# A change to a kernel

A Trainium2 kernel in raw Bass. Each change is traced through the code before it is run; then its result is given, and at the end why.

## The inputs

From the reference program:

~~~python
D_MODEL = 1024
BATCH = 1
SEQ = 256
DEPTH = 2
DEC_BATCH = 8
DEC_SEQ = 8
PAST_LEN = 2048
PAGE_SIZE = 128
D_MIX = 2 * D_MODEL
HG_WIDTH = D_MIX // 2
HG_KDIM = 128
HG_HEADS = HG_WIDTH // HG_KDIM
HG_VDIM = HG_WIDTH // HG_HEADS
HG_CHUNK = 32
LB_FLOOR = 1e-30
M_DINNER = D_MIX - HG_WIDTH
M_HEADDIM = 64
M_HEADS = M_DINNER // M_HEADDIM
M_DSTATE = 128
M_GROUPS = 2
CONV_W = 4
CONV_DIM = M_DINNER + 2 * M_GROUPS * M_DSTATE
M_CHUNK = 64
DT_MIN = 0.001
DT_MAX = 0.1
D_FF = 2816
EPS = 1e-6
PROJ_SIZES = (HG_HEADS * HG_KDIM, HG_HEADS * HG_KDIM, HG_HEADS * HG_VDIM, HG_HEADS * HG_VDIM, M_DINNER, CONV_DIM, M_HEADS)
D_PROJ = sum(PROJ_SIZES)
PROJ_SPLITS = tuple(int(s) for s in np.cumsum(PROJ_SIZES)[:-1])
kernel_name = "hymba_hgrn2_mamba2_macaron_step"
_drawn_inputs = setup_inputs
def setup_inputs(seed: int = 0) -> dict:
    key = jax.random.key(seed)
    ks = jax.random.split(key, 24)
    f32 = jnp.float32
    def nrm(k, shape, fan):
        return jax.random.normal(k, shape, f32) * (fan ** -0.5)
    def gauss(k, shape, s=1.0):
        return jax.random.normal(k, shape, f32) * s
    dt = jnp.exp(jax.random.uniform(ks[9], (DEPTH, M_HEADS), f32) * (math.log(DT_MAX) - math.log(DT_MIN)) + math.log(DT_MIN))
    return {
        "x_prompt": gauss(ks[0], (BATCH, SEQ, D_MODEL)),
        "x_sample": gauss(ks[1], (DEC_BATCH, DEC_SEQ, D_MODEL)),
        "state_hgrn": gauss(ks[2], (DEPTH, DEC_BATCH, HG_HEADS, HG_KDIM, HG_VDIM), 0.5),
        "state_ssm": gauss(ks[3], (DEPTH, DEC_BATCH, M_HEADS, M_HEADDIM, M_DSTATE), 0.5),
        "state_conv": gauss(ks[4], (DEPTH, DEC_BATCH, CONV_W - 1, CONV_DIM)),
        "w_in": nrm(ks[5], (DEPTH, D_MODEL, D_PROJ), D_MODEL),
        "hg_lb_logits": gauss(ks[6], (DEPTH, HG_HEADS * HG_KDIM)),
        "conv_w": nrm(ks[7], (DEPTH, CONV_W, CONV_DIM), CONV_W),
        "conv_b": gauss(ks[8], (DEPTH, CONV_DIM), 0.02),
        "dt_bias": dt + jnp.log(-jnp.expm1(-dt)),
        "a_log": jnp.log(jax.random.uniform(ks[10], (DEPTH, M_HEADS), f32, minval=1.0, maxval=16.0)),
        "d_skip": 1.0 + gauss(ks[11], (DEPTH, M_HEADS), 0.1),
        "hg_norm_w": 1.0 + gauss(ks[12], (DEPTH, HG_WIDTH), 0.05),
        "ssm_norm_w": 1.0 + gauss(ks[13], (DEPTH, M_DINNER), 0.05),
        "w_out": nrm(ks[14], (DEPTH, D_MIX, D_MODEL), D_MIX),
        "ffn1_w_gate": nrm(ks[15], (DEPTH, D_MODEL, D_FF), D_MODEL),
        "ffn1_w_up": nrm(ks[16], (DEPTH, D_MODEL, D_FF), D_MODEL),
        "ffn1_w_down": nrm(ks[17], (DEPTH, D_FF, D_MODEL), D_FF),
        "ffn2_w_gate": nrm(ks[18], (DEPTH, D_MODEL, D_FF), D_MODEL),
        "ffn2_w_up": nrm(ks[19], (DEPTH, D_MODEL, D_FF), D_MODEL),
        "ffn2_w_down": nrm(ks[20], (DEPTH, D_FF, D_MODEL), D_FF),
        "norm_gain": 1.0 + gauss(ks[21], (DEPTH, 6, D_MODEL), 0.05),
    }
def setup_inputs(seed=0):
    import zlib
    import numpy as np
    out = dict(_drawn_inputs(seed))
    spreads = {}
    factors = {}
    for name, (base, spread) in spreads.items():
        noise = np.random.default_rng([zlib.crc32(name.encode()), seed]).standard_normal(out[name].shape)
        drawn = base * np.exp(spread * noise) if base else spread * noise
        out[name] = __import__('jax').numpy.asarray(drawn.astype(out[name].dtype))
    for name, factor in factors.items():
        out[name] = (out[name] * factor).astype(out[name].dtype)
    return out
~~~

## The kernel

This version passes the check below. Parts that the changes do not touch are left out, as marked.

~~~python
from contextlib import ExitStack
import concourse.bass as bass
from concourse import mybir
F32 = mybir.dt.float32
F32R = mybir.dt.float32r
I32 = mybir.dt.int32
U8 = mybir.dt.uint8
ACT = mybir.ActivationFunctionType
ALU = mybir.AluOpType
ds = bass.ds
P = 128
LAYERS = 2
D = 1024
DT_ = D // P
SEQ = 256
NB, SL = 8, 8
NS = NB * SL
T = SEQ + NS
FF = 2816
FT = FF // P
KD = 128
HH_ = 8
HG = 4
MH, HD = 16, 64
PAIRS = MH // 2
CT = 12
CW = 4
PADP = CW - 1 + SEQ
PADS = CW - 1 + SL
XBW = PADP + NB * PADS
# ... lines 31 to 36 left out
UNIT = 2048
# ... lines 38 to 48 left out
C_GAIN, C_HGN, C_SSN, C_CB, C_CW, C_LBF, C_OML, C_DSK, C_DTB, C_A, C_END = (
    0, 48, 56, 64, 76, 124, 132, 140, 148, 164, 180)
NROW_A = 84
TILES = ((0, 128), (128, 128), (256, 64))
TURNS = (0, 2, 1)
SPARE = ((0, 0, 192), (1, 192, 128))
ROWS = ((slice(0, 128), slice(0, 2)), (slice(0, 64), slice(2, 3)))
class Signal:
    def __init__(self, ctx, nc, name, per_layer, before=0):
        self.sem = ctx.enter_context(nc.semaphore(name))
        self.per_layer, self.before = per_layer, before
    def after(self, l, n):
        return l * self.per_layer + (n + self.before)
# ... lines 62 to 64 left out
def build(nc, a, o, ctx):
    base = (nc.sbuf_base + 31) // 32 * 32
    top = nc.sbuf_usable_end
    def place(name, shape, dtype, at):
        size = 4 if dtype in (F32, F32R, I32) else 1
        n = size
        for s in shape[1:]:
            n *= s
        assert at + n <= top, (name, at + n, top)
        return nc.alloc_sbuf_tensor_at(name, shape, dtype, offset=at), (at + n + 31) // 32 * 32
    at = base
    X, at = place("X", [P, DT_, T], F32, at)
    at_xh = at
    XH, at = place("XH", [P, DT_, T], F32R, at)
    at_xl = at
    XL, at = place("XL", [P, DT_, T], F32R, at)
    at_hh = at
    HH, at = place("HH", [P, FT, T], F32R, at)
    at_hl = at
    HL, at = place("HL", [P, FT, T], F32R, at)
    RAW, at = place("RAW", [P, 2, UNIT], F32, at)
    WH, at = place("WH", [P, 2, UNIT], F32R, at)
    WL, at = place("WL", [P, 2, UNIT], F32R, at)
    IDENT, at = place("IDENT", [P, P], F32, at)
    ONES, at = place("ONES", [P, P], F32, at)
    TRI, at = place("TRI", [P, P], F32, at)
# ... lines 91 to 96 stand in the diff
    SEL, at = place("SEL", [P, HG, P], F32, at)
    PALL, at = place("PALL", [P, LAYERS, C_END], F32, at)
    PAR, at = place("PAR", [P, C_END], F32, at)
    EPST, at = place("EPST", [P, 1], F32, at)
    FREE, at = place("FREE", [P, 1], F32, at)
    FREEV, at = place("FREEV", [P, 1], F32, at)
    ROOT, at = place("ROOT", [P, T], F32, at)
    RINV, at = place("RINV", [P, T], F32, at)
    WDT, at = place("WDT", [P, DT_, MH], F32, at)
    DTT, at = place("DTT", [P, 3, MH], F32, at)
    DTW, at = place("DTW", [P, 5, 3, MH], F32, at)
    AT, at = place("AT", [P, 3, MH], F32, at)
    REM, at = place("REM", [P, 4, MH], F32, at)
    CUMS, at = place("CUMS", [P, 3, MH], F32, at)
    arena = at
# ... lines 112 to 120 left out
    IBK, e = place("IBK", [NS, NB], I32, e)
    FB, e = place("FB", [NS, 2, NB], F32, e)
# ... lines 123 to 147 left out
    ASM, e = place("ASM", [NS, HG, NS], F32, e)
    VTOK, e = place("VTOK", [P, 3, HG * KD], F32, e)
    KTOK, e = place("KTOK", [P, 3, HG * KD], F32, e)
    VM, e = place("VM", [NS, NB, KD], F32, e)
    tail = 16 * T * 4
    SIN0, e0 = place("SIN0", [P, NB, KD], F32, at_hh + tail)
    SIN1, e1 = place("SIN1", [P, NB, KD], F32, at_hl + tail)
# ... lines 155 to 161 left out
    XC, e = place("XC", [P, CT, T], F32, e)
    Z, _ = place("Z", [P, PAIRS, T], F32, at_hl + 8 * T * 4)
    at_dtx = e
    DTX, e = place("DTX", [P, 3, MH * HD], F32, e)
    BTOK, e = place("BTOK", [P, 3, 2 * P], F32, e)
    GM, em = place("GM", [P, 3, 2, P], F32, at_hh + tail + NB * KD * 4)
    assert em <= at_hl
    CROW, ec = place("CROW", [NB * 3 * 4, CT * P // 4], F32, at_hh + tail + (NB + HG) * KD * 4)
    assert ec <= at_hl
    CS, e2 = place("CS", [P, CT, 27], F32, at_acc)
    SIN2, e6 = place("SIN2", [P, NB, KD], F32, at_acc)
    WXB, e6 = place("WXB", [P, MH * HD], F32, e6)
    assert e6 <= at_acc + 2 * 4 * XBW * 4
    SIN = (SIN0, SIN1, SIN2)
    HSIN2 = [place(f"HSIN2{g}", [P, NB, KD], F32, at_hh + (4, 12)[g] * T * 4)[0] for g in range(2)]
    HSIN = [(SIN0, SIN1, s) for s in HSIN2]
    CO, _ = place("CO", [27, CT * P], F32, at_hh + 8 * T * 4)
    WX, e3 = place("WX", [P, 3, MH * HD], F32, at_xb)
    HT1, e3 = place("HT1", [P, MH * HD], F32, e3)
# ... lines 181 to 193 stand in the diff
    def gain(i, k):
        return PAR[:, C_GAIN + 8 * i + k:C_GAIN + 8 * i + k + 1]
    def col(c):
        return PAR[:, c:c + 1]
    def sig(name, per_layer=0, before=0):
        return Signal(ctx, nc, name, per_layer, before)
# ... lines 200 to 250 left out
    hs_in = tuple(sig(f"hs_in{s}", 2 * 16 * n) for s, n in enumerate(SLOT_HEADS))
    hs_stored = tuple(sig(f"hs_stored{s}", 2 * 16 * n, 16) for s, n in enumerate(SLOT_HEADS))
# ... lines 253 to 291 left out
    wx_ready = sig("wx_ready", 4)
    bmk_ready = sig("bmk_ready", 2)
    ht1p_ready = sig("ht1p_ready", 1)
    ht1_ready = sig("ht1_ready", 1)
    span_ready = sig("span_ready", 2 * PAIRS)
    seg_ready = sig("seg_ready", PAIRS)
    e_ready = sig("e_ready", 4 * PAIRS)
    st_ready = sig("st_ready", 2 * PAIRS)
    ms_in = tuple(sig(f"ms_in{s}", 16 * n) for s, n in enumerate((3, 3, 2)))
    ms_stored = tuple(sig(f"ms_stored{s}", 16 * n, 16) for s, n in enumerate((3, 3, 2)))
# ... lines 302 to 310 stand in the diff
    ssm_new = sig("ssm_new", PAIRS)
    sp_stored = (sig("sp_stored0", 4 * 16, 16), sig("sp_stored1", 4 * 16, 16))
    yz_ready = sig("yz_ready", 2)
    sqs_ready = sig("sqs_ready", 2)
    sstat_ready = sig("sstat_ready", 1)
    sroot_ready = sig("sroot_ready", 2)
    srinv_ready = sig("srinv_ready", 1)
    ysn_ready = sig("ysn_ready", PAIRS)
# ... lines 319 to 329 left out
    def _(sp):
        sp.dma_start(XROW[:, 0:2, :], a["x_prompt"][0].rearrange("(n p) d -> p n d", p=P)).then_inc(x_rows_in.sem, 16)
        sp.dma_start(XROW[0:NS, 2, :], a["x_sample"].rearrange("b t d -> (b t) d")).then_inc(x_rows_in.sem, 16)
        with nc.allow_non_contiguous_dma("small parameter rows"):
# ... lines 334 to 342 left out
            for hh in range(2):
                for l in range(LAYERS):
                    src = a["d_skip"].rearrange("l (i h) -> h l i", h=2)[hh:hh + 1, l, :]
                    sp.dma_start(PALL[64 * hh:64 * hh + 64, l, C_DSK:C_DSK + PAIRS],
                                 src.broadcast_to([64, PAIRS])).then_inc(params_in.sem, 16)
            for name, c in (("dt_bias", C_DTB), ("a_log", C_A)):
                src = a[name].rearrange("(o l) h -> o l h", o=1)
                sp.dma_start(PALL[:, :, c:c + MH], src.broadcast_to([P, LAYERS, MH])).then_inc(params_in.sem, 16)
# ... lines 351 to 373 left out
        def ssm_states_out(l, i):
            sp.wait_ge(spn_ready.sem, spn_ready.after(l, i + 1))
            sp.dma_start(o["ssm_prompt"][ds(l, 1), 0, 2 * i:2 * i + 2].rearrange("o h p n -> (o h p) n"),
                         SP[:, i % 2, :]).then_inc(sp_stored[i % 2].sem, 16)
            sp.wait_ge(ssm_new.sem, ssm_new.after(l, i + 1))
            sp.dma_start(o["ssm_sample"][ds(l, 1), :, 2 * i:2 * i + 2].rearrange("o b h p n -> (h p) (o b) n"),
                         SIN[i % 3][:]).then_inc(ms_stored[i % 3].sem, 16)
        for l in range(LAYERS):
            ffn(l, U_UP1, U_DOWN1, "ffn1_w_gate", "ffn1_w_up", "ffn1_w_down")
            for g in range(2):
                for c, c0 in enumerate((COL_F, COL_Q, COL_V, COL_GO)):
# ... lines 385 to 399 left out
            for i in range(PAIRS):
                ssm_states_out(l, i)
                if i + 3 < PAIRS:
# ... lines 403 to 407 left out
        for n in range(3):
            sp.wait_ge(yout_ready.sem, n + 1)
            dst = (o["y_prompt"][0][n * P:(n + 1) * P, :] if n < 2 else o["y_sample"].rearrange("b t d -> (b t) d"))
            sp.dma_start(dst, YROW[0:TILES[n][1], n, :]).then_inc(y_stored.sem, 16)
        sp.wait_ge(y_stored.sem, 48)
    @block.gpsimd
    def _(pool):
        nc.gpsimd.iota(IT[:], pattern=[[1, P]], base=0, channel_multiplier=0).then_inc(iota_done.sem, 1)
        nc.gpsimd.iota(IS[:], pattern=[[0, P]], base=0, channel_multiplier=1).then_inc(iota_done.sem, 1)
        nc.gpsimd.iota(IBK[:], pattern=[[-SL, NB]], base=0, channel_multiplier=1).then_inc(iota_done.sem, 1)
        def blocked(src, n):
            return (src.rearrange("p (o v) -> p o v", o=1).broadcast_to([NS, NB, n]),
                    BLK[:].rearrange("p (b o) -> p b o", o=1).broadcast_to([NS, NB, n]))
        def hgrn(l, g):
# ... lines 422 to 426 left out
            one = ONES[:, 0:1].rearrange("p (a b) -> p a b", a=1).broadcast_to([P, HG, T])
# ... lines 428 to 430 left out
            for h in range(HG):
# ... lines 432 to 436 left out
                nc.gpsimd.tensor_tensor(VM[:], *blocked(VTOK[0:NS, 2, h * KD:(h + 1) * KD], KD),
# ... lines 438 to 442 left out
                nc.gpsimd.tensor_tensor(
                    s[:], s[:],
                    PROJ[g][0][:, h, SEQ + SL - 1:T:SL].rearrange("p (b o) -> p b o", o=1).broadcast_to([P, NB, KD]),
                    ALU.mult).then_inc(decayed.sem, 1)
        def blocked_keys(g):
            nc.gpsimd.tensor_tensor(
                BMK[:], BTOK[0:NS, 2, g * P:(g + 1) * P].rearrange("p (o v) -> p o v", o=1).broadcast_to([NS, NB // 2, P]),
                BLK4[:].rearrange("p (b o) -> p b o", o=1).broadcast_to([NS, NB // 2, P]), ALU.mult).then_inc(bmk_ready.sem, 1)
        def mamba(l):
            pool.wait_ge(xc_ready.sem, xc_ready.after(l, 6))
            nc.gpsimd.tensor_tensor(CS[:, :, 0:3], XB[:, :, SEQ:PADP],
                                    ONES[:, 0:1].rearrange("p (a b) -> p a b", a=1).broadcast_to([P, CT, 3]),
                                    ALU.mult).then_inc(cs_ready.sem, 1)
            nc.gpsimd.tensor_copy(
                CS[:, :, 3:27].rearrange("p c (b j) -> p c b j", j=3),
                XB[:, :, PADP:].rearrange("p c (b j) -> p c b j", j=PADS)[:, :, :, SL:]).then_inc(cs_ready.sem, 1)
            pool.wait_ge(rem_ready.sem, rem_ready.after(l, 3))
            pool.wait_ge(cs_ready.sem, cs_ready.after(l, 2))
            for j, n in enumerate(TURNS):
                tn = TILES[n][1]
                pool.wait_ge(dtx_ready.sem, dtx_ready.after(l, j + 1))
                nc.gpsimd.tensor_tensor(
                    WX[0:tn, n, :].rearrange("p (h d) -> p h d", d=HD),
                    DTX[0:tn, n, :].rearrange("p (h d) -> p h d", d=HD),
                    REM[0:tn, n, :].rearrange("p (h o) -> p h o", o=1).broadcast_to([tn, MH, HD]),
                    ALU.mult).then_inc(wx_ready.sem, 1)
# ... lines 469 to 474 stand in the diff
                pool.wait_ge(hts_turned.sem, hts_turned.after(l, i + 1))
                pool.wait_ge(e_ready.sem, e_ready.after(l, 4 * i + 4))
# ... lines 477 to 483 stand in the diff
                    blocked_keys(1)
        def ffn(l, f):
            def pair(j, par):
                pool.wait_ge(sg_ready.sem, sg_ready.after(l, j) + 1)
                nc.gpsimd.tensor_tensor(SR[:, par], SG[:, par],
                                        RINV[:].rearrange("p (o t) -> p o t", o=1).broadcast_to([P, 2, T]),
# ... lines 490 to 501 left out
    def _(act):
        def copy(out, in_, scale=1.0):
            return nc.scalar.activation(out, in_, ACT.Copy, scale=scale)
        def split_hi(l, u):
# ... lines 506 to 508 left out
            copy(WH[:, slot, :], RAW[:, slot, :]).then_inc(hi_ready.sem, 1)
# ... lines 510 to 512 left out
        for n, (t0, tn) in enumerate(TILES):
            act.wait_ge(x_turned.sem, n + 1)
            copy(X[:, :, t0:t0 + tn],
                 PS[:, 2 * n:2 * n + 2, :].rearrange("p b (k t) -> p (b k) t", t=P)[:, :, 0:tn]).then_inc(x_ready.sem, 1)
        act.wait_ge(lb_step.sem, 3)
        nc.scalar.activation(LBW[:, 3:5], LBW[:, 3:5], ACT.Exp).then_inc(lb_exp.sem, 1)
        nc.scalar.activation(PALL[:, :, C_A:C_A + MH], PALL[:, :, C_A:C_A + MH], ACT.Exp).then_inc(lb_exp.sem, 1)
        for s in (s2_stored, *hs_stored, *ms_stored, *sp_stored):
            copy(FREE[:], EPST[:]).then_inc(s.sem, 16)
            act.wait_ge(s.sem, 16)
        def high(l, i, c):
            act.wait_ge(xn_ready.sem, xn_ready.after(l, 8 * i + 2 * c + 2))
            copy(XH[:, 2 * c:2 * c + 2], XN[:, 2 * c:2 * c + 2]).then_inc(xh_ready.sem, 1)
# ... lines 526 to 539 left out
        def post_norm(l, i, last_unit):
            act.wait_ge(unit_done.sem, unit_done.after(l, last_unit + 1))
            for c in range(4):
                copy(MS[:, 2 * c:2 * c + 2], PS[:, 2 * c:2 * c + 2, 0:T]).then_inc(ms_ready.sem, 1)
# ... lines 544 to 547 left out
        def ffn(l, f, up, down):
            def pair(j, par, gate, up_):
# ... lines 550 to 555 left out
                copy(HH[:, ds(j * 2 - 22 * f, 2), :], HF[:, par]).then_inc(hh_ready.sem, 1)
# ... lines 557 to 565 left out
            copy(HH[:, 20:22, :], HF[:, 0]).then_inc(hh_ready.sem, 1)
# ... lines 567 to 578 left out
        def projected(l, g, c):
# ... lines 580 to 589 left out
            elif c < 4:
                copy(qf[:, h], ps, QSCALE).then_inc(q_ready.sem, 1)
            elif c < 6:
                copy(vf[:, h], ps).then_inc(v_ready.sem, 1)
            else:
                nc.scalar.activation(go[:, h], ps, ACT.Silu).then_inc(go_ready.sem, 1)
        def conv_input(l, j):
# ... lines 597 to 601 left out
            copy(XB[:, 2 * j:2 * j + 2, CW - 1:PADP], PS[:, 6:8, 0:SEQ]).then_inc(xb_ready.sem, 1)
            copy(XB[:, 2 * j:2 * j + 2, PADP:].rearrange("p c (b j) -> p c b j", j=PADS)[:, :, :, CW - 1:],
                 PS[:, 6:8, SEQ:T].rearrange("p c (b j) -> p c b j", j=SL)).then_inc(xb_ready.sem, 1)
        def values(l, g):
            for j, n in enumerate(TURNS):
                tn = TILES[n][1]
                act.wait_ge(vturn_ready.sem, vturn_ready.after(l, g * 3 + j + 1))
                copy(VTOK[0:tn, n, :], PS[0:tn, 4 + j % 2, :]).then_inc(vtok_ready.sem, 1)
        def newest_tap(l, q):
# ... lines 611 to 614 left out
            for c in range(4):
                k = 4 * q + c
                nc.scalar.activation(ACC[:, q % 2, c, 0:CVW], XB[:, k, CW - 1:XBW], ACT.Identity, bias=col(C_CB + k),
                                     scale=col(C_CW + 3 * CT + k)).then_inc(acc_ready.sem, 1)
        def conv_silu(l, q):
            act.wait_ge(tap_ready.sem, tap_ready.after(l, 12 * q + 12))
            nc.scalar.activation(XC[:, 4 * q:4 * q + 4, 0:SEQ], ACC[:, q % 2, :, 0:SEQ], ACT.Silu).then_inc(xc_ready.sem, 1)
            nc.scalar.activation(
                XC[:, 4 * q:4 * q + 4, SEQ:].rearrange("p c (b j) -> p c b j", j=SL),
                ACC[:, q % 2, :, PADP:].rearrange("p c (b j) -> p c b j", j=PADS)[:, :, :, 0:SL], ACT.Silu).then_inc(xc_ready.sem, 1)
# ... lines 625 to 630 left out
        def hgrn(l, g):
# ... lines 632 to 641 left out
            if g == 1:
                act.wait_ge(cturn_ready.sem, cturn_ready.after(l, 1))
                for c in range(3):
                    copy(XB[:, c::3, PADP:].rearrange("p q (b j) -> p q b j", j=PADS)[:, :, :, 0:CW - 1],
                         PS[:, 5, c * 96:(c + 1) * 96].rearrange("p (b j q) -> p q b j", b=NB, q=4)).then_inc(pads_ready.sem, 1)
            for j, n in enumerate(TURNS):
                tn = TILES[n][1]
                act.wait_ge(kturn_ready.sem, kturn_ready.after(l, g * 3 + j + 1))
                copy(KTOK[0:tn, n, :], PS[0:tn, j % 2, :]).then_inc(ktok_ready.sem, 1)
# ... lines 651 to 653 left out
            copy(S1[:], PS[:, 4, :].rearrange("p (h v) -> p h v", v=KD)).then_inc(s1_ready.sem, 1)
# ... lines 655 to 678 left out
            copy(HH[:, 4 * g:4 * g + 4, :], SQO[:]).then_inc(ohh_ready.sem, 1)
        def softplus(l):
            for f in range(2):
                for r, n in ROWS:
                    if f == 0:
                        act.wait_ge(dt_step.sem, dt_step.after(l, 4))
                        nc.scalar.activation(DTW[r, 2, n], DTW[r, 1, n], ACT.Exp).then_inc(dt_exp.sem, 1)
# ... lines 686 to 688 left out
        def mamba(l):
# ... lines 690 to 693 left out
            gate(l, 2)
            act.wait_ge(xc_ready.sem, xc_ready.after(l, 2))
            newest_tap(l, 2)
            conv_silu(l, 1)
            gate(l, 3)
            act.wait_ge(remp_ready.sem, remp_ready.after(l, 1))
# ... lines 700 to 705 stand in the diff
                copy(CUMS[r, n], PS[r, 1, 64:112].rearrange("p (n h) -> p n h", h=MH)[:, n]).then_inc(cum_ready.sem, 1)
            def decays(i):
                act.wait_ge(span_ready.sem, span_ready.after(l, 2 * i + 1))
                nc.scalar.activation(ST[:, i % 2].rearrange("p n h t -> p (n h t)"), ST[:, i % 2].rearrange("p n h t -> p (n h t)"), ACT.Exp
                                     ).then_inc(e_ready.sem, 1)
                act.wait_ge(span_ready.sem, span_ready.after(l, 2 * i + 2))
# ... lines 712 to 722 stand in the diff
                tn = TILES[n][1]
                act.wait_ge(xturn_ready.sem, xturn_ready.after(l, j + 1))
                copy(BTOK[0:tn, n, :], PS[0:tn, 5 if j == 1 else 2, 0:2 * P]).then_inc(btok_ready.sem, 1)
            act.wait_ge(ht1p_ready.sem, ht1p_ready.after(l, 1))
            copy(HT1[:].rearrange("p (g c) -> p g c", g=2), PS[:, 0:2, :]).then_inc(ht1_ready.sem, 1)
            act.wait_ge(csturn_ready.sem, csturn_ready.after(l, 1))
            copy(CO[:].rearrange("p (b c) -> p b c", b=3), PS[0:27, 5:8, :]).then_inc(co_ready.sem, 1)
# ... lines 730 to 742 stand in the diff
            split_hi(l, unit(U_OUT + 2))
            split_hi(l, unit(U_OUT + 3))
            act.wait_ge(sstat_ready.sem, sstat_ready.after(l, 1))
            for b, t, n in SPARE:
                nc.scalar.activation(SQS[:, 0:2, t:t + n], PS[:, b:8:4, T:T + n], ACT.Sqrt, bias=EPST[:], scale=2.0 / D
                                     ).then_inc(sroot_ready.sem, 1)
            act.wait_ge(co_stored.sem, co_stored.after(l, 32))
            for c in range(4):
                act.wait_ge(ysn_ready.sem, ysn_ready.after(l, 2 * c + 2))
                copy(HH[:, 8 + 2 * c:10 + 2 * c, :], Z[:, 2 * c:2 * c + 2]).then_inc(yh_ready.sem, 1)
            for s in ms_stored + sp_stored:
# ... lines 754 to 759 left out
        for l in range(LAYERS):
            act.dma_start(WDT[:], a["w_in"][ds(l, 1), :, COL_DT:COL_DT + MH].rearrange("o (k p) h -> p (o k) h", p=P)
# ... lines 762 to 781 left out
        for n, (t0, tn) in enumerate(TILES):
            act.wait_ge(yout_turned.sem, n + 1)
            copy(YROW[0:tn, n, :].rearrange("p (b c) -> p b c", b=2), PS[0:tn, 2 * n:2 * n + 2, :]).then_inc(yout_ready.sem, 1)
    @block.vector
    def _(dve):
        V = nc.vector
# ... lines 788 to 794 left out
            for n in range(2):
                V.memset(FREEV[:], 0.0).then_inc(s.sem, 1)
                dve.wait_ge(s.sem, n + 1)
        V.memset(FREEV[:], 0.0).then_inc(ohg_ready.sem, 1)
        dve.wait_ge(ohg_ready.sem, 1)
# ... lines 800 to 805 stand in the diff
        dve.wait_ge(const_step.sem, 4)
        V.tensor_copy(FIX[:], IX[:]).then_inc(const_step.sem, 1)
        V.tensor_scalar(IDENT[:], FIT[:], 0.0, None, ALU.is_equal).then_inc(const_step.sem, 1)
        V.tensor_scalar(TRI[:], FIT[:], 0.0, None, ALU.is_ge).then_inc(const_step.sem, 1)
        V.tensor_scalar(USTR[:], FIT[:], 0.0, None, ALU.is_lt).then_inc(const_step.sem, 1)
        dve.wait_ge(const_step.sem, 8)
        V.scalar_tensor_tensor(TRI8[:], FIX[0:NS, 0:NS], 8.0, TRI[0:NS, 0:NS], ALU.is_lt, ALU.mult).then_inc(const_step.sem, 1)
# ... lines 813 to 818 stand in the diff
        V.tensor_copy(MASK[:, 0], IDENT[:]).then_inc(const_step.sem, 1)
        V.tensor_tensor(MASK[:, 1:8], FGE[:, 0:7], FGE[:, 1:8], ALU.subtract).then_inc(const_step.sem, 1)
        V.tensor_scalar(FB[:, 0], IBK[:], 0.0, None, ALU.is_ge).then_inc(const_step.sem, 1)
        V.tensor_scalar(FB[:, 1], IBK[:], float(SL), None, ALU.is_ge).then_inc(const_step.sem, 1)
        for h in range(HG):
            V.tensor_scalar(SEL[:, h], IS[:], 32.0 * h, None, ALU.is_equal).then_inc(const_step.sem, 1)
        dve.wait_ge(const_step.sem, 23 + HG)
        for h in range(2):
            r, c = slice(32 * h, 32 * h + 32), slice(4 * h, 4 * h + 4)
# ... lines 828 to 843 left out
        V.tensor_tensor(LBW[:, 5], LBW[:, 3], LBW[:, 4], ALU.add).then_inc(lb_step.sem, 1)
# ... lines 845 to 850 left out
        V.tensor_tensor(LBW[:, 5], LBW[:, 3], LBW[:, 4], ALU.add).then_inc(lb_step.sem, 1)
# ... lines 852 to 856 left out
        V.tensor_scalar(PALL[:, :, C_OML:C_OML + 8], LBW[:, 0:2], -1.0, 1.0, ALU.mult, ALU.add).then_inc(lb_step.sem, 1)
        V.tensor_scalar(PALL[:, :, C_A:C_A + MH], PALL[:, :, C_A:C_A + MH], -1.0, None, ALU.mult).then_inc(lb_step.sem, 1)
# ... lines 859 to 885 left out
        def post_norm(l, i, last_unit, then=None):
# ... lines 887 to 894 left out
            def add(c):
                dve.wait_ge(scaled_ready.sem, scaled_ready.after(l, 8 * i + 2 * c + 2))
                V.tensor_tensor(X[:, 2 * c:2 * c + 2], X[:, 2 * c:2 * c + 2], MS[:, 2 * c:2 * c + 2], ALU.add).then_inc(x_ready.sem, 1)
# ... lines 898 to 906 left out
        def ffn(l, f, up, down):
            def pair(j, par, hl, gate, up_):
# ... lines 909 to 911 left out
                V.tensor_tensor(SG[:, par], PS[:, 4 * par:4 * par + 2, 0:T],
                                RINV[:].rearrange("p (o t) -> p o t", o=1).broadcast_to([P, 2, T]), ALU.mult).then_inc(gr_ready.sem, 1)
# ... lines 914 to 947 left out
        def decays(l, g):
            pre, kf = PROJ[g][0:2]
            dve.wait_ge(fsig_ready.sem, fsig_ready.after(l, g * 4 + 4))
            for h in range(HG):
                w = [col(g * 4 + (b + h)) for b in (C_OML, C_LBF)]
                V.tensor_scalar(pre[:, h], pre[:, h], w[0], w[1], ALU.mult, ALU.add).then_inc(fk_ready.sem, 1)
                V.tensor_scalar(kf[:, h], kf[:, h], w[0], None, ALU.mult).then_inc(fk_ready.sem, 1)
        def older_tap(l, q, j):
            for c in range(4):
# ... lines 957 to 962 left out
                V.scalar_tensor_tensor(acc, XB[:, k, j:j + CVW], col(C_CW + CT * j + k), acc, ALU.mult, ALU.add).then_inc(tap_ready.sem, 1)
        def hgrn(l, g):
# ... lines 965 to 1002 left out
            for h in range(HG):
# ... lines 1004 to 1006 left out
                V.tensor_tensor(s, s, PS[:, 4:6, :], ALU.add).then_inc(snew_ready.sem, 1)
# ... lines 1008 to 1028 left out
            c = slice(4 * g, 4 * g + 4)
            V.tensor_tensor(HL[:, c, :], SQO[:], HH[:, c, :].bitcast(F32), ALU.subtract).then_inc(ohl_ready.sem, 1)
        def dt_first(l):
            dve.wait_ge(dtp_ready.sem, dtp_ready.after(l, 1))
            for r, n in ROWS:
                V.tensor_tensor(DTW[r, 0, n], PS[r, 7, 0:48].rearrange("p (n h) -> p n h", h=MH)[:, n],
                                PAR[r, C_DTB:C_DTB + MH].rearrange("p (o h) -> p o h", o=1).broadcast_to([r.stop, n.stop - n.start, MH]),
                                ALU.add).then_inc(dt_step.sem, 1)
# ... lines 1037 to 1039 left out
        def dt_rest(l):
# ... lines 1041 to 1045 left out
            step(2, lambda r, n: V.tensor_scalar(DTW[r, 1, n], DTW[r, 2, n], 1.0, -1.0, ALU.add, ALU.add))
# ... lines 1047 to 1049 left out
            step(6, lambda r, n: V.scalar_tensor_tensor(DTW[r, 3, n], DTW[r, 1, n], 0.0, DTW[r, 3, n], ALU.is_equal, ALU.add))
            step(7, lambda r, n: V.tensor_tensor(DTW[r, 3, n], DTW[r, 3, n], DTW[r, 2, n], ALU.mult))
            step(8, lambda r, n: V.scalar_tensor_tensor(DTT[r, n], DTW[r, 0, n], 0.0, DTW[r, 3, n], ALU.max, ALU.add))
            step(9, lambda r, n: V.tensor_tensor(
                AT[r, n], DTT[r, n],
                PAR[r, C_A:C_A + MH].rearrange("p (o h) -> p o h", o=1).broadcast_to([r.stop, n.stop - n.start, MH]), ALU.mult))
        def spans(l, i):
# ... lines 1057 to 1059 left out
            if i > 1:
                dve.wait_ge(y_ready.sem, y_ready.after(l, i - 1))
            for n, (t0, tn) in enumerate(TILES):
                for h in range(2):
                    q = V.tensor_scalar(ST[:, i % 2, n, h] if n < 2 else STS[:, i % 2, h], PS[0:tn, 4 + h, t0:t0 + tn],
# ... lines 1065 to 1067 left out
        def mamba(l):
# ... lines 1069 to 1074 left out
            for j, n in enumerate(TURNS):
                tn = TILES[n][1]
                dve.wait_ge(xturn_ready.sem, xturn_ready.after(l, j + 1))
                b = 3 if j == 1 else 0
                V.tensor_tensor(DTX[0:tn, n, :].rearrange("p (h d) -> p h d", d=HD),
                                PS[0:tn, b:b + 2, :].rearrange("p b (h d) -> p (b h) d", d=HD),
                                DTT[0:tn, n, :].rearrange("p (h o) -> p h o", o=1).broadcast_to([tn, MH, HD]),
                                ALU.mult).then_inc(dtx_ready.sem, 1)
                dve.wait_ge(g_ready.sem, g_ready.after(l, j + 1))
                tri = TRI if n < 2 else TRI8
                V.tensor_tensor(GM[0:tn, n, :, 0:tn], PS[0:tn, 6 + j % 2, 0:2 * P].rearrange("p (g t) -> p g t", g=2)[:, :, 0:tn],
                                tri[:].rearrange("p (o t) -> p o t", o=1).broadcast_to([tn, 2, tn]), ALU.mult).then_inc(gm_ready.sem, 1)
            dve.wait_ge(gm_ready.sem, gm_ready.after(l, 3))
            def weigh(i):
                g = i // 4
                dve.wait_ge(e_ready.sem, e_ready.after(l, 4 * i + 1))
                s = ST[:, i % 2]
                V.tensor_tensor(s, s, GM[:, 0:2, g:g + 1, :].broadcast_to([P, 2, 2, P]), ALU.mult).then_inc(st_ready.sem, 1)
                dve.wait_ge(e_ready.sem, e_ready.after(l, 4 * i + 2))
                s = STS[:, i % 2]
                V.tensor_tensor(s, s, GM[0:NS, 2, g:g + 1, 0:NS].broadcast_to([NS, 2, NS]), ALU.mult).then_inc(st_ready.sem, 1)
            weigh(0)
# ... lines 1097 to 1119 stand in the diff
                V.tensor_tensor(Z[:, 4 * g:4 * g + 4], XC[:, 4 * g:4 * g + 4], Z[:, 4 * g:4 * g + 4], ALU.mult).then_inc(yz_ready.sem, 1)
            split_lo(l, unit(U_OUT + 2))
            split_lo(l, unit(U_OUT + 3))
            dve.wait_ge(sroot_ready.sem, sroot_ready.after(l, 2))
            V.reciprocal(SQS[:, 0:2], SQS[:, 0:2]).then_inc(srinv_ready.sem, 1)
            dve.wait_ge(srinv_ready.sem, srinv_ready.after(l, 1))
            for k in range(PAIRS):
                V.scalar_tensor_tensor(Z[:, k], Z[:, k], col(C_SSN + k), SQS[:, k // 4], ALU.mult, ALU.mult).then_inc(ysn_ready.sem, 1)
# ... lines 1128 to 1161 left out
    def _(pe):
        pe.wait_ge(consts_done.sem, 1)
        pe.wait_ge(x_rows_in.sem, 32)
        for n, (t0, tn) in enumerate(TILES):
            for k in range(DT_):
                c = (k % 4) * P
                q = pe.transpose(PS[:, 2 * n + k // 4, c:c + tn], XROW[0:tn, n, k * P:(k + 1) * P], IDENT[0:tn, 0:tn])
            q.then_inc(x_turned.sem, 1)
        pe.wait_ge(params_in.sem, 16 * 12)
        for l in range(LAYERS):
            pe.transpose(PS[:, 6, l * NROW_A:(l + 1) * NROW_A], PROWA[:, l, :], IDENT[0:NROW_A, 0:NROW_A])
            q = pe.transpose(PS[:, 7, l * 48:(l + 1) * 48], PROWB[:, l, :], IDENT[0:48, 0:48])
# ... lines 1174 to 1182 left out
        def by_columns(l, u, banks, arriving=None):
            slot, n, _ = u
            pe.wait_ge(lo_ready.sem, lo_ready.after(l, n) + 1)
            for s, b in enumerate(banks):
# ... lines 1187 to 1200 left out
        def stat(l, n, sem, per_tile, bank=0):
# ... lines 1202 to 1236 left out
        def turn(src, n, bank, sem):
            t0, tn = TILES[n]
# ... lines 1239 to 1260 left out
        def hgrn(l, g):
# ... lines 1262 to 1292 left out
            if g == 1:
                for c in range(3):
                    q = pe.transpose(PS[:, 5, c * 96:(c + 1) * 96], CROW[:, c * P:(c + 1) * P], IDENT[0:96, 0:96])
# ... lines 1296 to 1298 left out
            for j, n in enumerate(TURNS):
# ... lines 1300 to 1303 left out
            for n, s in enumerate((sp1_ready, sp2_ready)):
# ... lines 1305 to 1307 left out
                for h in range(HG):
                    c = slice(h * KD, (h + 1) * KD)
# ... lines 1310 to 1312 left out
            for h in range(HG):
                c = slice(h * KD, (h + 1) * KD)
# ... lines 1315 to 1317 left out
                pe.matmul(PS[:, h, P:SEQ], VTOK[:, 1, c], APR[:, 1, h], start=True, stop=False, skip_group_check=True)
                pe.matmul(PS[:, h, P:SEQ], S1[:, h], W[:, 0, h, P:SEQ], start=False, stop=True, skip_group_check=True)
                pe.matmul(PS[:, h, SEQ:T], VTOK[0:NS, 2, c], ASM[:, h], start=True, stop=False, skip_group_check=True)
                for b in range(NB):
                    t = SEQ + SL * b
                    q = pe.matmul(PS[:, h, t:t + SL], HSIN[g][s][:, b], W[:, 0, h, t:t + SL], start=False, stop=(b == NB - 1),
                                  skip_group_check=True)
# ... lines 1325 to 1330 left out
                for b in range(2):
                    q = pe.matmul(PS[:, 4 + b, :], KTOK[0:NS, 2, c], VM[:, 4 * b:4 * b + 4, :].rearrange("p b v -> p (b v)"),
# ... lines 1333 to 1351 left out
        def mamba(l):
# ... lines 1353 to 1361 left out
            for n, (t0, tn) in enumerate(TILES):
                u = USTR if n < 2 else USTR8
                pe.matmul(PS[0:tn, 1, n * MH:(n + 1) * MH], u[:], AT[0:tn, n, :], start=True, stop=True)
            pe.matmul(PS[:, 1, 3 * MH:4 * MH], USTR[:], AT[:, 0, :], start=True, stop=False)
            pe.matmul(PS[:, 1, 3 * MH:4 * MH], ONES[:], AT[:, 1, :], start=False, stop=True)
            for n, (t0, tn) in enumerate(TILES):
                tri = TRI if n < 2 else TRI8
# ... lines 1369 to 1374 stand in the diff
                    pe.wait_ge(span_ready.sem, span_ready.after(l, 2 * i))
                    pe.wait_ge(e_ready.sem, e_ready.after(l, 4 * i))
                for h in range(2):
                    r = slice(32 * h, 32 * h + MH)
                    c = 32 * h + 2 * i + h
                    q = pe.matmul(PS[:, 4 + h, 0:T], IDENT[r, c:c + 1].broadcast_to([MH, P]), CUMT[r, :], start=True, stop=True)
                q.then_inc(seg_ready.sem, 1)
            pe.wait_ge(z_ready.sem, z_ready.after(l, 4))
            pe.wait_ge(cum_ready.sem, cum_ready.after(l, 4))
            running_sums(0)
# ... lines 1385 to 1387 left out
            for j, n in enumerate(TURNS):
                t0, tn = TILES[n]
                b, bb = (3, 5) if j == 1 else (0, 2)
                if j == 1:
                    pe.wait_ge(span_ready.sem, span_ready.after(l, 2))
                    pe.wait_ge(e_ready.sem, e_ready.after(l, 4))
# ... lines 1394 to 1397 left out
                for k in range(10):
                    c = (k % 4) * P
                    q = pe.transpose(PS[0:tn, (b + k // 4) if k < 8 else bb, c:c + P], XC[:, k, t0:t0 + tn], IDENT[:])
                q.then_inc(xturn_ready.sem, 1)
                for g in range(2):
                    q = pe.matmul(PS[0:tn, 6 + j % 2, g * P:g * P + tn], XC[:, 8 + g, t0:t0 + tn], XC[:, 10 + g, t0:t0 + tn],
                                  start=True, stop=True)
                q.then_inc(g_ready.sem, 1)
            pe.wait_ge(wx_ready.sem, wx_ready.after(l, 1))
            pe.wait_ge(dtx_ready.sem, dtx_ready.after(l, 3))
            for g in range(2):
                q = pe.matmul(PS[:, g, :], BTOK[:, 0, g * P:(g + 1) * P], WX[:, 0, g * 512:(g + 1) * 512], start=True, stop=True)
# ... lines 1410 to 1413 left out
            for c in range(CT):
                q = pe.transpose(PS[0:27, 5 + c // 4, (c % 4) * P:(c % 4 + 1) * P], CS[:, c, :], IDENT[:])
            q.then_inc(csturn_ready.sem, 1)
            pe.wait_ge(co_ready.sem, co_ready.after(l, 1))
            pe.wait_ge(wx_ready.sem, wx_ready.after(l, 3))
# ... lines 1419 to 1440 stand in the diff
                for b in range(NB):
                    q = pe.transpose(PS[:, 6 + b // 4, (b % 4) * P:(b % 4 + 1) * P], SIN[i % 3][:, b], IDENT[:])
                q.then_inc(hts_turned.sem, 1)
                pe.wait_ge(bmk_ready.sem, bmk_ready.after(l, g + 1))
                if i:
                    pe.wait_ge(ssm_new.sem, ssm_new.after(l, i))
                for b in range(2):
# ... lines 1448 to 1461 stand in the diff
            by_rows(l, unit(U_OUT + 1), 2)
            pe.wait_ge(sqs_ready.sem, sqs_ready.after(l, 2))
            for g in range(2):
                for b, t, n in SPARE:
                    for k in range(4):
                        q = pe.matmul(PS[:, b + 4 * g, T:T + n], ONES[:], SQS[:, 4 * g + k, t:t + n], start=False, stop=(k == 3),
                                      skip_group_check=True)
# ... lines 1469 to 1487 left out
        for k in range(DT_):
            if k % 2 == 0:
                pe.wait_ge(x_ready.sem, x_ready.after(LAYERS, 0) - 3 + k // 2)
            for n, (t0, tn) in enumerate(TILES):
                q = pe.transpose(PS[0:tn, 2 * n + k // 4, (k % 4) * P:(k % 4 + 1) * P], X[:, k, t0:t0 + tn], IDENT[:])
# ... lines 1493 to 1497 left out
_OUTS = (("y_prompt", (1, SEQ, D)), ("y_sample", (NB, SL, D)),
         ("hgrn_prompt", (LAYERS, 1, HH_, KD, KD)), ("ssm_prompt", (LAYERS, 1, MH, HD, P)),
         ("conv_prompt", (LAYERS, 1, CW - 1, CT * P)), ("hgrn_sample", (LAYERS, NB, HH_, KD, KD)),
         ("ssm_sample", (LAYERS, NB, MH, HD, P)), ("conv_sample", (LAYERS, NB, CW - 1, CT * P)))
# ... lines 1502 to 1512 left out
~~~

## The check

Each version is built for the chip and then run in the instruction-level simulator with its race detector on. The run must end, and the outputs must be finite and agree with the reference within bounds. A version can fail by a data race, a semaphore race, a deadlock, NaN or inf, wrong values, a read of memory that it has not written, or a refusal by the build. The simulator fills memory that was never written with NaN and refuses most reads of bytes that still belong to an earlier tile.

## Change 1, to the kernel above

~~~diff
--- before.py
+++ after.py
@@ -91,6 +91,7 @@
     USTR, at = place("USTR", [P, P], F32, at)
     TRI8, at = place("TRI8", [NS, NS], F32, at)
     USTR8, at = place("USTR8", [NS, NS], F32, at)
+    TRI8P, at = place("TRI8P", [NS, P], F32, at)
     MASK, at = place("MASK", [P, 8, P], U8, at)
     BLK, at = place("BLK", [NS, NB], F32, at)
     BLK4, at = place("BLK4", [NS, NB // 2], F32, at)
@@ -181,13 +182,15 @@
     assert e3 <= at_xb + CT * XBW * 4
     ST, e4 = place("ST", [P, 2, 2, 2, P], F32, at_xh)
     STS, e4 = place("STS", [NS, 2, 2, NS], F32, e4)
-    EC, e4 = place("EC", [P, 2, T], F32, e4)
-    Y2, e4 = place("Y2", [P, T], F32, e4)
+    DEC, e4 = place("DEC", [P, 2, NB], F32, e4)
+    ECX, e4 = place("ECX", [P, 2, MH], F32, e4)
+    YX, e4 = place("YX", [P, 2, 2, HD], F32, e4)
     SP, e4 = place("SP", [P, 2, P], F32, e4)
     assert e4 <= at_xl
     HTS, e5 = place("HTS", [P, NB, P], F32, at_xl)
     BMK, e5 = place("BMK", [NS, NB // 2, P], F32, e5)
     CUMT, e5 = place("CUMT", [32 + MH, T], F32, e5)
+    CM, e5 = place("CM", [P, 2, 2, P], F32, e5)
     assert e5 <= at_hh
     SQS, _ = place("SQS", [P, PAIRS, T], F32, at_xb)
     PS = ctx.enter_context(nc.psum_tensor("PS", [P, 8, 512], F32))
@@ -302,9 +305,12 @@
     hts_turned = sig("hts_turned", PAIRS)
     hts_ready = sig("hts_ready", PAIRS)
     y_ready = sig("y_ready", PAIRS)
-    y2_ready = sig("y2_ready", PAIRS)
+    cm_ready = sig("cm_ready", 3)
+    ecx_ready = sig("ecx_ready", 1)
+    yx_raw = sig("yx_raw", PAIRS)
+    yx_ready = sig("yx_ready", 4 * PAIRS)
     ydone = sig("ydone", PAIRS)
-    ystep = sig("ystep", 2 * PAIRS)
+    tri8p_step = sig("tri8p_step")
     supd_ready = sig("supd_ready", PAIRS)
     sdecayed = sig("sdecayed", PAIRS)
     spn_ready = sig("spn_ready", PAIRS)
@@ -469,6 +475,13 @@
             nc.gpsimd.tensor_tensor(
                 WXB[:].rearrange("p (h d) -> p h d", d=HD), DTX[:, 0, :].rearrange("p (h d) -> p h d", d=HD),
                 REM[:, 3, :].rearrange("p (h o) -> p h o", o=1).broadcast_to([P, MH, HD]), ALU.mult).then_inc(wx_ready.sem, 1)
+            nc.gpsimd.memset(CM[:], 0.0).then_inc(cm_ready.sem, 1)
+            pool.wait_ge(cm_ready.sem, cm_ready.after(l, 1))
+            for r in range(2):
+                c = slice(SL * r, SL * r + SL)
+                nc.gpsimd.tensor_copy(
+                    CM[:, :, r].rearrange("p g (j c) -> p g j c", c=32)[:, :, :, c],
+                    XC[:, 10:12, SEQ:T].rearrange("p g (j c) -> p g j c", c=2 * SL)[:, :, :, c]).then_inc(cm_ready.sem, 1)
             pool.wait_ge(btok_ready.sem, btok_ready.after(l, 3))
             blocked_keys(0)
             for i in range(PAIRS):
@@ -477,7 +490,7 @@
                 s = SIN[i % 3]
                 nc.gpsimd.tensor_tensor(
                     s[:], s[:],
-                    EC[:, i % 2, SEQ + SL - 1:T:SL].rearrange("p (b o) -> p b o", o=1).broadcast_to([P, NB, P]),
+                    DEC[:, i % 2].rearrange("p (b o) -> p b o", o=1).broadcast_to([P, NB, P]),
                     ALU.mult).then_inc(sdecayed.sem, 1)
                 if i == 3:
                     pool.wait_ge(supd_ready.sem, supd_ready.after(l, 4))
@@ -700,6 +713,7 @@
             for k, (r, n) in enumerate(ROWS):
                 nc.scalar.activation(REM[r, n], PS[r, 1, 0:48].rearrange("p (n h) -> p n h", h=MH)[:, n], ACT.Exp).then_inc(rem_ready.sem, 1)
             nc.scalar.activation(REM[:, 3], PS[:, 1, 48:64], ACT.Exp).then_inc(rem_ready.sem, 1)
+            nc.scalar.activation(ECX[:], PS[:, 1, 80:144].rearrange("p (n c) -> p n c", c=32)[:, :, 0:MH], ACT.Exp).then_inc(ecx_ready.sem, 1)
             for r in (slice(0, MH), slice(32, 32 + MH)):
                 copy(CUMT[r, :], PS[r, 0, 0:T]).then_inc(cum_ready.sem, 1)
             for r, n in ROWS:
@@ -712,11 +726,10 @@
                 nc.scalar.activation(STS[:, i % 2].rearrange("p h t -> p (h t)"), STS[:, i % 2].rearrange("p h t -> p (h t)"), ACT.Exp
                                      ).then_inc(e_ready.sem, 1)
                 if i > 1:
-                    act.wait_ge(ystep.sem, ystep.after(l, 2 * i - 2))
                     act.wait_ge(sdecayed.sem, sdecayed.after(l, i - 1))
                 for h in range(2):
                     r = slice(HD * h, HD * h + HD)
-                    nc.scalar.activation(EC[r, i % 2], PS[r, 4 + h, 0:T], ACT.Exp).then_inc(e_ready.sem, 1)
+                    nc.scalar.activation(DEC[r, i % 2], PS[r, 4 + h, SEQ + SL - 1:T:SL], ACT.Exp).then_inc(e_ready.sem, 1)
             decays(0)
             conv_silu(l, 2)
             for j, n in enumerate(TURNS):
@@ -730,13 +743,23 @@
             act.wait_ge(co_ready.sem, co_ready.after(l, 1))
             act.dma_start(o["conv_prompt"][ds(l, 1), 0].rearrange("o j c -> (o j) c"), CO[0:3, :]).then_inc(co_stored.sem, 16)
             act.dma_start(o["conv_sample"][ds(l, 1)].rearrange("o b j c -> (o b j) c"), CO[3:27, :]).then_inc(co_stored.sem, 16)
+            act.wait_ge(ecx_ready.sem, ecx_ready.after(l, 1))
             for i in range(PAIRS):
+                act.wait_ge(hts_turned.sem, hts_turned.after(l, i + 1))
+                if i:
+                    act.wait_ge(yx_raw.sem, yx_raw.after(l, i))
+                copy(HTS[:].rearrange("p (c b) n -> p c (b n)", c=2), PS[:, 6:8, :]).then_inc(hts_ready.sem, 1)
+                act.wait_ge(yx_raw.sem, yx_raw.after(l, i + 1))
+                if i:
+                    act.wait_ge(y_ready.sem, y_ready.after(l, i))
+                for s in range(2):
+                    for h in range(2):
+                        c = P * s + HD * h
+                        copy(YX[:, s, h], PS[:, 1, c:c + HD], ECX[:, s, 2 * i + h:2 * i + h + 1]).then_inc(yx_ready.sem, 1)
+                act.wait_ge(sp_stored[i % 2].sem, sp_stored[i % 2].after(l, i // 2 * 16))
+                copy(SP[:, i % 2], PS[:, 1, 2 * P:3 * P]).then_inc(spn_ready.sem, 1)
                 if i + 1 < PAIRS:
                     decays(i + 1)
-                act.wait_ge(hts_turned.sem, hts_turned.after(l, i + 1))
-                if i:
-                    act.wait_ge(y2_ready.sem, y2_ready.after(l, i))
-                copy(HTS[:].rearrange("p (c b) n -> p c (b n)", c=2), PS[:, 6:8, :]).then_inc(hts_ready.sem, 1)
             for g in range(2):
                 act.wait_ge(yz_ready.sem, yz_ready.after(l, g + 1))
                 nc.scalar.activation(SQS[:, 4 * g:4 * g + 4], Z[:, 4 * g:4 * g + 4], ACT.Square).then_inc(sqs_ready.sem, 1)
@@ -800,6 +823,7 @@
         V.memset(FREEV[:], 0.0).then_inc(ohl_ready.sem, 1)
         V.memset(ONES[:], 1.0).then_inc(const_step.sem, 1)
         V.memset(EPST[:], EPS).then_inc(const_step.sem, 1)
+        V.memset(TRI8P[:], 0.0).then_inc(tri8p_step.sem, 1)
         dve.wait_ge(iota_done.sem, 3)
         V.tensor_tensor(IX[:], IT[:], IS[:], ALU.bitwise_xor).then_inc(const_step.sem, 1)
         V.tensor_tensor(FIT[:], IT[:], IS[:], ALU.subtract).then_inc(const_step.sem, 1)
@@ -813,6 +837,9 @@
         V.scalar_tensor_tensor(USTR8[:], FIX[0:NS, 0:NS], 8.0, USTR[0:NS, 0:NS], ALU.is_lt, ALU.mult).then_inc(const_step.sem, 1)
         V.tensor_tensor(FIT[:], FIX[:], TRI[:], ALU.mult).then_inc(const_step.sem, 1)
         dve.wait_ge(const_step.sem, 11)
+        dve.wait_ge(tri8p_step.sem, 1)
+        V.tensor_copy(TRI8P[:].rearrange("p (j c) -> p j c", c=32)[:, :, 0:2 * SL],
+                      TRI8[:].rearrange("p (j c) -> p j c", c=2 * SL)).then_inc(tri8p_step.sem, 1)
         for i in range(8):
             V.tensor_scalar(FGE[:, i], FIT[:], float(1 << i), None, ALU.is_ge).then_inc(const_step.sem, 1)
         dve.wait_ge(const_step.sem, 19)
@@ -1097,23 +1124,14 @@
             for i in range(PAIRS):
                 if i + 1 < PAIRS:
                     spans(l, i + 1)
-                dve.wait_ge(y_ready.sem, y_ready.after(l, i + 1))
-                V.scalar_tensor_tensor(XC[:, i], XC[:, i], col(C_DSK + i), PS[:, 0, 0:T], ALU.mult, ALU.add).then_inc(ystep.sem, 1)
-                dve.wait_ge(sp_stored[i % 2].sem, sp_stored[i % 2].after(l, i // 2 * 16))
-                V.tensor_copy(SP[:, i % 2], PS[:, 0, T:T + P]).then_inc(spn_ready.sem, 1)
-                if i + 1 < PAIRS:
-                    weigh(i + 1)
-                dve.wait_ge(y2_ready.sem, y2_ready.after(l, i + 1))
-                dve.wait_ge(e_ready.sem, e_ready.after(l, 4 * i + 4))
-                if i:
-                    dve.wait_ge(ydone.sem, ydone.after(l, i))
-                V.tensor_tensor(Y2[:, P:T], PS[:, 1, P:T], EC[:, i % 2, P:T], ALU.mult).then_inc(ystep.sem, 1)
                 dve.wait_ge(sdecayed.sem, sdecayed.after(l, i + 1))
                 dve.wait_ge(supd_ready.sem, supd_ready.after(l, i + 1))
                 s = SIN[i % 3][:].rearrange("p (c b) n -> p c (b n)", c=2)
                 V.tensor_tensor(s, s, PS[:, 2:4, :], ALU.add).then_inc(ssm_new.sem, 1)
-                dve.wait_ge(ystep.sem, ystep.after(l, 2 * i + 2))
-                V.tensor_tensor(XC[:, i, P:T], XC[:, i, P:T], Y2[:, P:T], ALU.add).then_inc(ydone.sem, 1)
+                if i + 1 < PAIRS:
+                    weigh(i + 1)
+                dve.wait_ge(y_ready.sem, y_ready.after(l, i + 1))
+                V.scalar_tensor_tensor(XC[:, i], XC[:, i], col(C_DSK + i), PS[:, 0, 0:T], ALU.mult, ALU.add).then_inc(ydone.sem, 1)
             dve.wait_ge(z_ready.sem, z_ready.after(l, 4))
             dve.wait_ge(ydone.sem, ydone.after(l, PAIRS))
             for g in range(2):
@@ -1369,6 +1387,7 @@
                 pe.matmul(PS[0:tn, 1, (4 + n) * MH:(5 + n) * MH], tri[:], AT[0:tn, n, :], start=True, stop=True)
                 for r in range(2):
                     q = pe.matmul(PS[32 * r:32 * r + MH, 0, t0:t0 + tn], AT[0:tn, n, :], tri[:], start=True, stop=True)
+            q = pe.matmul(PS[:, 1, 7 * MH:8 * MH], TRI8P[:], AT[0:NS, 2, :], start=True, stop=True)
             q.then_inc(remp_ready.sem, 1)
             def running_sums(i):
                 if i:
@@ -1419,22 +1438,6 @@
             for i in range(PAIRS):
                 g = i // 4
                 cc = slice(i * P, (i + 1) * P)
-                if i + 1 < PAIRS:
-                    running_sums(i + 1)
-                if i:
-                    pe.wait_ge(spn_ready.sem, spn_ready.after(l, i))
-                else:
-                    pe.wait_ge(ht1_ready.sem, ht1_ready.after(l, 1))
-                    pe.wait_ge(wx_ready.sem, wx_ready.after(l, 4))
-                pe.matmul(PS[:, 0, T:T + P], WXB[:, cc], BTOK[:, 0, g * P:(g + 1) * P], start=True, stop=False)
-                pe.matmul(PS[:, 0, T:T + P], WX[:, 1, cc], BTOK[:, 1, g * P:(g + 1) * P], start=False, stop=True)
-                pe.wait_ge(st_ready.sem, st_ready.after(l, 2 * i + 2))
-                for n, (t0, tn) in enumerate(TILES):
-                    for h in range(2):
-                        c = (2 * i + h) * HD
-                        q = pe.matmul(PS[HD * h:HD * h + HD, 0, t0:t0 + tn], DTX[0:tn, n, c:c + HD],
-                                      ST[:, i % 2, n, h] if n < 2 else STS[:, i % 2, h], start=True, stop=True)
-                q.then_inc(y_ready.sem, 1)
                 pe.wait_ge(ms_in[i % 3].sem, ms_in[i % 3].after(l, (i // 3 + 1) * 16))
                 if i:
                     pe.wait_ge(hts_ready.sem, hts_ready.after(l, i))
@@ -1448,14 +1451,40 @@
                     r = slice(32 * b, 32 * b + 32)
                     q = pe.matmul(PS[:, 2 + b, :], WX[r, 2, cc], BMK[r].rearrange("p b n -> p (b n)"), start=True, stop=True)
                 q.then_inc(supd_ready.sem, 1)
+                if i:
+                    pe.wait_ge(spn_ready.sem, spn_ready.after(l, i))
+                else:
+                    pe.wait_ge(ht1_ready.sem, ht1_ready.after(l, 1))
+                    pe.wait_ge(wx_ready.sem, wx_ready.after(l, 4))
+                pe.matmul(PS[:, 1, 2 * P:3 * P], WXB[:, cc], BTOK[:, 0, g * P:(g + 1) * P], start=True, stop=False)
+                pe.matmul(PS[:, 1, 2 * P:3 * P], WX[:, 1, cc], BTOK[:, 1, g * P:(g + 1) * P], start=False, stop=True)
+                pe.matmul(PS[:, 1, 0:P], XC[:, 10 + g, P:SEQ], HT1[:, cc], start=True, stop=True)
+                if i + 1 < PAIRS:
+                    running_sums(i + 1)
                 pe.wait_ge(hts_ready.sem, hts_ready.after(l, i + 1))
+                if i == 0:
+                    pe.wait_ge(cm_ready.sem, cm_ready.after(l, 3))
+                for r in range(2):
+                    for j in range(4):
+                        p = slice(32 * j, 32 * j + 32)
+                        q = pe.matmul(PS[p, 1, P:2 * P], CM[:, g, r, p], HTS[:, 2 * j + r], start=(r == 0), stop=(r == 1))
+                q.then_inc(yx_raw.sem, 1)
+                pe.wait_ge(st_ready.sem, st_ready.after(l, 2 * i + 2))
                 if i:
-                    pe.wait_ge(ystep.sem, ystep.after(l, 2 * i))
-                pe.matmul(PS[:, 1, P:SEQ], HT1[:, cc], XC[:, 10 + g, P:SEQ], start=True, stop=True)
-                for b in range(NB):
-                    t = SEQ + SL * b
-                    q = pe.matmul(PS[:, 1, t:t + SL], HTS[:, b], XC[:, 10 + g, t:t + SL], start=True, stop=True)
-                q.then_inc(y2_ready.sem, 1)
+                    pe.wait_ge(ydone.sem, ydone.after(l, i))
+                for n, (t0, tn) in enumerate(TILES):
+                    for h in range(2):
+                        c = (2 * i + h) * HD
+                        pe.matmul(PS[HD * h:HD * h + HD, 0, t0:t0 + tn], DTX[0:tn, n, c:c + HD],
+                                  ST[:, i % 2, n, h] if n < 2 else STS[:, i % 2, h], start=(n == 0), stop=(n == 0),
+                                  skip_group_check=True)
+                pe.wait_ge(yx_ready.sem, yx_ready.after(l, 4 * i + 2))
+                pe.matmul(PS[:, 0, P:SEQ], YX[:, 0].rearrange("p h d -> p (h d)"), IDENT[:], start=False, stop=True,
+                          skip_group_check=True)
+                pe.wait_ge(yx_ready.sem, yx_ready.after(l, 4 * i + 4))
+                pe.matmul(PS[:, 0, SEQ:T].rearrange("p (j c) -> p j c", c=2 * SL), YX[:, 1].rearrange("p h d -> p (h d)"),
+                          IDENT[:].rearrange("p (j c) -> p j c", c=32)[:, :, 0:2 * SL], start=False, stop=True,
+                          skip_group_check=True).then_inc(y_ready.sem, 1)
             pe.wait_ge(ohl_ready.sem, ohl_ready.after(l, 2))
             pe.wait_ge(ssm_new.sem, ssm_new.after(l, PAIRS))
             by_rows(l, unit(U_OUT), 0, first=True)
~~~

### Trace

1. Diff inventory.
 - TRI8P [64,128], 512 B per partition, among the constants.
 - EC and Y2 leave the XH area; DEC, ECX and YX enter it. CM enters the XL area.
 - Signals: y2_ready and ystep go; cm_ready, ecx_ready, yx_raw, yx_ready and tri8p_step come.
 - Pool: memset and two copies into CM; the state decay reads DEC.
 - ACT: ECX from bank 1; DEC from banks 4 and 5; the pair loop now does HTS, YX and the SP copy, then `decays(i + 1)`.
 - DVE: TRI8P is built; the pair loop is now spans, ssm_new, weigh, then one XC update from bank 0.
 - PE: a TRI8P matmul into bank 1 columns 112:128; the pair body is reordered, with SP and raw Y in bank 1 and y accumulated in bank 0.

2. Space. XH: ST 4096 + STS 1024 + DEC 64 + ECX 128 + YX 1024 + SP 1024 = 7360 of 10240. XL: HTS 4096 + BMK 2048 + CUMT 1280 + CM 2048 = 9472 of 10240. Both asserts hold. The arena total cannot be formed because its lines are left out; growth there is 512 B.

3. Is TRI8P written before PE reads it? The memset raises tri8p_step to 1; the copy follows `dve.wait_ge(const_step.sem, 11)`, and TRI8 is increment 9. Later const_step waits on the same strict FIFO precede consts_done, so the first layer finds it ready.

4. ECX reads columns 80:96 (tile 1 sums) and 112:128 (TRI8P sums, 7*16 = 112). All 128 rows are written in both. Slot 32j+c holds token 16j+c for c < 16; the other slots have exp(0) = 1. The read comes before the CUMT and CUMS copies on ACT, and PE waits for `cum_ready.after(l, 4)` before touching bank 1 again. ScalarE's queue is strict FIFO, which closes that read.

5. CM. Pool waited for xc_ready 6 at the start of mamba, so XC rows 10 and 11 exist. The memset is awaited with `cm_ready.after(l, 1)`; copies r = 0 and 1 write disjoint columns. Their patterns are [P,2,4,8] on both sides, all SBUF, legal for Pool. PE waits for count 3.

6. CM matmuls. Output is partitions 32j..32j+31, columns 128:256 of bank 1. r = 0 starts four groups in four different quadrants and r = 1 closes them. The Trainium skill's PSUM page makes `first_mm` clear only bank × written quadrants, so no group clears another's bits. HTS index 2j+r matches the batch of tokens 16j+8r to 16j+8r+7.

7. Accumulation in bank 0. n = 0 starts partitions 0:64 and 64:128 separately; n = 1 and 2 find clear bits and overwrite; the two YX matmuls then find set bits and add. Row slot 32j+c against IDENT columns 32j+c, c < 16, gives token 16j+c. The values are right.

8. Could the new order deadlock?
 - i = 0: running_sums(1) needs span_ready 2 and e_ready 4, both from before the loop. ACT's HTS copy gives hts_ready 1, PE gives yx_raw 1, ACT gives yx_ready 4, PE gives y_ready 1. ACT's decays(1) uses DVE's spans(1), which needs seg_ready 2, already given.
 - i = 3: PE needs span_ready 8, e_ready 16, st_ready 8, ydone 3, all from trip 2. Pool's supd_ready 4 wait is met by trip 3 and frees bmk_ready 2 for trip 4.
 - i = 7: no running_sums, no decays. No cycle appears in the printed lines.

9. Reuse inside the loop. HTS overwrite waits for `yx_raw.after(l, i)`. YX overwrite waits for `y_ready.after(l, i)`. DEC slot i%2 waits for sdecayed i-1, covering pair i-2. PE's bank 1 writes at pair i wait for `spn_ready.after(l, i)`; the SP copy follows the YX copies on ACT, so bank 1 is free. Bank 0 writes wait for `ydone.after(l, i)`. Every one of these guards runs from a pair to the next; what guards pair 7 against the code after the loop?

10. The code after the loop is `pe.wait_ge(ohl_ready.sem, ohl_ready.after(l, 2))`, `pe.wait_ge(ssm_new.sem, ssm_new.after(l, PAIRS))`, `by_rows(l, unit(U_OUT), 0, first=True)`. In the old DVE order, the XC read of bank 0, the SP copy from bank 0 and the Y2 read of bank 1 all stood before the `ssm_new` increment of the same pair. So ssm_new 8 implied that banks 0 and 1 had been read.

11. In the new DVE order, pair 7 increments ssm_new to 8 first, then waits for `y_ready.after(l, i + 1)` = 8, then reads `PS[:, 0, 0:T]` and increments ydone. PE increments y_ready to 8 with its last matmul and goes on. ssm_new 8 needs only sdecayed 8 and supd_ready 8, both possible well before, so it no longer orders the bank 0 read. Nothing printed on PE waits for ydone 8.

12. Bank 1 has the same gap. At pair 7 PE waits for yx_ready 32, which covers the YX copies; ACT then waits for sp_stored and runs `copy(SP[:, i % 2], PS[:, 1, 2 * P:3 * P])`. PE awaits spn_ready only up to 7 in the loop, never 8 afterwards.

13. Does the output projection write those banks? The body of by_rows is left out. `post_norm` reads `PS[:, 2 * c:2 * c + 2, 0:T]` for c = 0..3, eight banks with T columns, so the projection fills banks 0 and 1. Could its weight waits order it? Printed post-loop code splits only U_OUT + 2 and U_OUT + 3; units U_OUT and U_OUT + 1 are not split after the loop on the printed lines, so their wait would not cover the last reads.

14. Consequence: PE writes bank 0 while DVE reads pair 7's y from the same columns, and bank 1 while ACT copies SP. The skill's PSUM page says two engines on one bank × quadrant raise a collision rather than being arbitrated.

15. Weighing. Layouts, counts and space hold. The moved ssm_new increment drops the only visible order between the last reads of banks 0 and 1 and the out-projection's writes, in both layers. The race detector is expected to report a data race on PSUM; wrong values would only follow from it. The remaining doubt is an unseen wait inside by_rows.

Verdict before the run: it fails with a data race (chance of passing: 10 in 100).

### Result

The version failed with a data race.

~~~text
PsumBankConflict: PSUM bank conflict (core 0): DVE READ(PS) and the earlier PE WRITE(PS) both use PSUM bank 0, partitions 0-31, and nothing orders them: the earlier instruction is PE instruction #3581 and engine DVE is only synchronized with PE instructions through #3578.
Prior Instruction I-7502 :  PE Matmult out=[dt.float32@PS_set:[[4096, 128], [1, 320]]] in=[dt.float32r@HH_52_set:[[7040, 128], [1, 320]], dt.float32r@WL_56_set+2048:[[4096, 128], [1, 128]]] start_tensor_calc=False stop_tensor_calc=False tile_size=(128, 128) tile_position=(0, 0) 
Current Instruction I-3444 : DVE TensorScalarPtr wait:S[y_ready]>=8 out=[dt.float32@XC_123_set+2240:[[3840, 128], [1, 320]]] in=[dt.float32@XC_123_set+2240:[[3840, 128], [1, 320]], dt.float32@PAR_69_set+147:[[180, 128], [1, 1]], dt.float32@PS_set:[[4096, 128], [1, 320]]] op0=AluOpType.mult reverse0=False op1=AluOpType.add reverse1=False apply_transpose=False is_tensor_scalar_addr=False is_scalar_tensor_tensor=True is_tensor_tensor_scan=False negate_second_output=False  update:S[ydone]++1
~~~

## Trying a fix

Step 11 found it: the XC update waiting for y_ready 8 reads bank 0, columns 0:320, ordered only through PE #3578, while projection matmul #3581 already writes them. Step 12 names the same unguarded SP copy in bank 1; PE needs waits for ydone 8 and spn_ready 8.

~~~diff
--- before.py
+++ after.py
@@ -1488,4 +1488,6 @@
             pe.wait_ge(ohl_ready.sem, ohl_ready.after(l, 2))
             pe.wait_ge(ssm_new.sem, ssm_new.after(l, PAIRS))
+            pe.wait_ge(ydone.sem, ydone.after(l, PAIRS))
+            pe.wait_ge(spn_ready.sem, spn_ready.after(l, PAIRS))
             by_rows(l, unit(U_OUT), 0, first=True)
             by_rows(l, unit(U_OUT + 1), 2)
~~~

Both waits stand before by_rows, so its writes follow the last DVE read of bank 0 and the last ACT read of bank 1, in each layer. Their producers need only y_ready 8, yx_ready 32 and earlier stores, all independent of the projection, so no cycle arises. Banks 2 to 7 are covered by ssm_new, sdecayed and hts_ready. What remains is a fault hidden later, in left-out lines or layer 1. Chance of passing: 87 in 100.

The patched version passed the check.

With both waits the run finds no race between the projection and the last reads of banks 0 and 1; the patched version was not run on a chip. It cures the fault, giving up only overlap of the projection with those reads. The waits were not tested apart. "need only y_ready 8, yx_ready 32 and earlier stores" is false: DVE also waits for `sdecayed` and `supd_ready`, ACT for `yx_raw`, and ACT raises `yx_ready` itself.

## Why change 1 failed

The Trainium skill's PSUM page gives the deciding rule: accesses by two engines to one bank and quadrant have to be ordered, since the chip does not arbitrate; an overlap there raises an error and can give the reader wrong data (not run on a chip here).

Before the change, DVE's program order protected these lines: each pair's reads of banks 0 and 1 stood ahead of its `ssm_new` increment.

The trace in hindsight. Step 11 decided it, and step 10 names correctly what protected the passing kernel.

Step 13 rested on left-out lines, the body of `by_rows` and its weight waits; the failing run settles that doubt for bank 0.

Step 12's second gap, the last SP copy from bank 1, is not named by the message; the missing wait follows from the printed ACT and PE lines, while the projection's write to bank 1 lies in the left-out body of `by_rows`. The patched version closes the gap with the `spn_ready` wait.

Step 15 is wrong for bank 1 in blaming the moved `ssm_new` increment: the SP copy there was handed to ACT, and no place of that increment in DVE's loop would have ordered pair 7's copy before the projection.

To carry over. When a change moves an engine's last PSUM read behind the increment that a later phase waits for, or hands that read to another engine, check the wait after the loop as well as those inside it: the later phase's writes must be ordered after the last reads, by other engines, of each bank and quadrant that they reuse.
